# A change to a kernel

A Trainium2 kernel in raw Bass for eight cores. Each change is traced through the code before it is run; then its result is given, and at the end why.

## The inputs

From the reference program:

~~~python
D_MODEL = 1024
BATCH = 8
SEQ = 2048
DEPTH = 2
DEC_BATCH = 128
DEC_SEQ = 8
PAST_LEN = 16384
PAGE_SIZE = 128
MIX = D_MODEL
W_A = MIX // 4
W_B = MIX // 4
W_C = MIX // 4
W_D = MIX - W_A - W_B - W_C
K_A = 3
H_B = 4
DV = W_B // H_B
DK = DV // 2
GATE_RANK = 16
GATE_TAU = 16.0
GLA_CHUNK = 16
K_C = 31
H_D = 4
D_CHUNK = 128
D_FF = 4 * D_MODEL
ALPHA = (2 * DEPTH) ** 0.25
BETA = (8 * DEPTH) ** -0.25
LN_EPS = 1e-5
SEG = (3 * W_A, H_B * DK, H_B * DK, W_B, W_B, GATE_RANK, 2 * W_C, 2 * W_D)
IN_COLS = int(sum(SEG))
SPLIT_AT = tuple(int(s) for s in np.cumsum(SEG)[:-1])
kernel_name = 'hymba_style_conv_gla_conformer_gmlp_step'
def setup_inputs(seed: int = 0) -> dict:
    key = jax.random.key(seed)
    ks = jax.random.split(key, 32)
    def nrm(k, shape, s):
        return jax.random.normal(k, shape, jnp.float32) * s
    return {
        'x_prompt': nrm(ks[0], (BATCH, SEQ, D_MODEL), 1.0),
        'x_sample': nrm(ks[1], (DEC_BATCH, DEC_SEQ, D_MODEL), 1.0),
        'state_conv_a': nrm(ks[2], (DEPTH, DEC_BATCH, K_A - 1, W_A), 1.0),
        'state_gla': nrm(ks[3], (DEPTH, DEC_BATCH, H_B, DK, DV), 0.5),
        'state_conv_c': nrm(ks[4], (DEPTH, DEC_BATCH, K_C - 1, W_C), 0.5),
        'w_in': nrm(ks[5], (DEPTH, D_MODEL, IN_COLS), D_MODEL ** -0.5),
        'a_conv_w': nrm(ks[6], (DEPTH, K_A, W_A), K_A ** -0.5),
        'b_gate_w2': nrm(ks[7], (DEPTH, GATE_RANK, H_B * DK), GATE_RANK ** -0.5),
        'b_gate_b': nrm(ks[8], (DEPTH, H_B * DK), 0.01),
        'b_norm_g': 1.0 + nrm(ks[9], (DEPTH, W_B), 0.01),
        'c_conv_w': nrm(ks[10], (DEPTH, K_C, W_C), K_C ** -0.5),
        'c_conv_b': nrm(ks[11], (DEPTH, W_C), 0.01),
        'c_ln_g': 1.0 + nrm(ks[12], (DEPTH, W_C), 0.01),
        'c_ln_b': nrm(ks[13], (DEPTH, W_C), 0.01),
        'd_ln_g': 1.0 + nrm(ks[14], (DEPTH, W_D), 0.01),
        'd_ln_b': nrm(ks[15], (DEPTH, W_D), 0.01),
        'd_ws': nrm(ks[16], (DEPTH, H_D, D_CHUNK, D_CHUNK), D_CHUNK ** -0.5),
        'd_bs': 1.0 + nrm(ks[17], (DEPTH, H_D, D_CHUNK), 0.01),
        'w_out': nrm(ks[18], (DEPTH, MIX, D_MODEL), BETA * MIX ** -0.5),
        'ln1_g': 1.0 + nrm(ks[19], (DEPTH, D_MODEL), 0.01),
        'ln1_b': nrm(ks[20], (DEPTH, D_MODEL), 0.01),
        'w_ff1': nrm(ks[21], (DEPTH, D_MODEL, D_FF), D_MODEL ** -0.5),
        'w_ff2': nrm(ks[22], (DEPTH, D_FF, D_MODEL), BETA * D_FF ** -0.5),
        'ln2_g': 1.0 + nrm(ks[23], (DEPTH, D_MODEL), 0.01),
        'ln2_b': nrm(ks[24], (DEPTH, D_MODEL), 0.01),
    }
~~~

## The kernel

This version passes the check below. Parts that the changes do not touch are left out, as marked.

~~~python
import os
import numpy as np
import ml_dtypes
from contextlib import ExitStack
import concourse.bass as bass
import concourse.mybir as mybir
from concourse.bass_utils import run_bass_kernel_spmd
F32 = mybir.dt.float32
BF16 = mybir.dt.bfloat16
ALU = mybir.AluOpType
AF = mybir.ActivationFunctionType
AX = mybir.AxisListType
DEPTH = 2
ALPHA = float((2 * DEPTH) ** 0.25)
EPS = 1e-5
NCV = 77
GR = 64
ENGS = ("pe", "act", "dve", "pool", "sp")
NSB = 4
WCOLS = 4224
TABLES = {AF.Exp: {6}, AF.Ln: {6}, AF.Silu: {18}, AF.Tanh: {11, 18}, AF.Gelu_apprx_tanh: {11}}
def I(name, *a, **k):
    return lambda e: getattr(e, name)(*a, **k)
class Op:
    __slots__ = ("eng", "fns", "reads", "writes", "deps", "signal", "cnt", "dkey", "didx", "cost",
                 "lat", "nbytes", "key", "tab", "seq", "left", "succ", "ready", "order", "edges")
    def __init__(self, eng, fns, reads, writes, dkey, cost, lat, nbytes, tab):
        self.eng = eng
        self.fns = fns
        self.reads = reads
        self.writes = writes
        self.deps = []
        self.edges = []
        self.signal = False
        self.cnt = 0
        self.dkey = dkey
        self.didx = 0
        self.cost = cost
        self.lat = lat
        self.nbytes = nbytes
        self.tab = tab
        self.key = 0.0
        self.seq = 0
        self.left = 0
        self.succ = []
        self.ready = 0.0
        self.order = 0
class Prog:
    def __init__(self, nc):
        self.nc = nc
        self.all = []
        self.lw = {}
        self.rd = {}
        self.span = []
        self.cur = None
    def phase(self, start, length=1.0):
        self.cur = (start, length, [])
        self.span.append(self.cur)
    def add(self, eng, fns, reads=(), writes=(), dkey=None, cost=100.0, lat=60.0, nbytes=0, tab=None):
        ps_r = [r for r in reads if r[0] == "ps"]
        if ps_r:
            reads = [r for r in reads if r[0] != "ps"]
            writes = list(writes) + [r for r in ps_r if r not in writes]
        if not isinstance(fns, list):
            fns = [fns]
        op = Op(eng, fns, tuple(reads), tuple(writes), dkey, cost, lat, nbytes, tab)
        deps = []
        for r in op.reads:
            w = self.lw.get(r)
            if w is not None:
                deps.append(w)
        for w in op.writes:
            p = self.lw.get(w)
            if p is not None:
                deps.append(p)
            q = self.rd.get(w)
            if q:
                deps.extend(q)
        for r in op.reads:
            self.rd.setdefault(r, []).append(op)
        for w in op.writes:
            self.lw[w] = op
            self.rd[w] = []
        seen = set()
        for d in deps:
            if id(d) in seen or d is op:
                continue
            seen.add(id(d))
            op.deps.append(d)
        op.seq = len(self.all)
        self.all.append(op)
        self.cur[2].append(op)
        return op
    def pe(self, mms, reads=(), writes=()):
        cost = sum(c for _, c in mms)
        return self.add("pe", [f for f, _ in mms], reads, writes, cost=cost, lat=200.0)
    def act(self, fn, reads=(), writes=(), n=512, tab=None):
        return self.add("act", fn, reads, writes, cost=190.0 + 0.833 * n, lat=60.0, tab=TABLES.get(tab))
    def dve(self, fn, reads=(), writes=(), n=512, rate=1.04):
        return self.add("dve", fn, reads, writes, cost=130.0 + rate * n, lat=60.0)
    def pool(self, fn, reads=(), writes=(), n=64):
        return self.add("pool", fn, reads, writes, cost=800.0 + 2.3 * n, lat=60.0)
    def dma(self, q, out, in_, reads=(), writes=(), dkey=None, nbytes=65536, **kw):
        cost = 1300.0 if q == "pool" else 70.0
        return self.add(q, I("dma_start", out=out, in_=in_, **kw), reads, writes, dkey=(q, dkey), cost=cost,
                        lat=2000.0, nbytes=nbytes)
    def set_keys(self):
        for start, length, ops in self.span:
            tot = sum(o.cost for o in ops if o.eng == "pe") or 1.0
            cum = 0.0
            for o in ops:
                o.key = start + length * cum / tot
                if o.eng == "pe":
                    cum += o.cost
    def schedule(self):
        self.set_keys()
        for o in self.all:
            o.left = len(o.deps)
            o.succ = []
            o.ready = 0.0
        for o in self.all:
            for d in o.deps:
                d.succ.append(o)
        ready = {e: [] for e in ENGS}
        for o in self.all:
            if o.left == 0:
                ready[o.eng].append(o)
        free = {e: 0.0 for e in ENGS}
        out = {e: [] for e in ENGS}
        dma_free = 0.0
        table = None
        n = len(self.all)
        done = 0
        while done < n:
            be, bt = None, 1e18
            for e in ENGS:
                if ready[e]:
                    t = max(free[e], min(o.ready for o in ready[e]))
                    if t < bt:
                        be, bt = e, t
            best, bk = None, None
            for o in ready[be]:
                if o.ready <= bt:
                    k = o.key
                    if be == "act" and o.tab and table is not None and not (o.tab & table):
                        k += 0.08
                    if bk is None or (k, o.seq) < bk:
                        best, bk = o, (k, o.seq)
            o = best
            ready[be].remove(o)
            cost = o.cost
            if be == "act" and o.tab:
                if table is not None and (o.tab & table):
                    table = o.tab & table
                else:
                    cost += 1300.0
                    table = set(o.tab)
            end = bt + cost
            free[be] = end
            fin = end + o.lat
            if o.dkey is not None:
                s = max(end, dma_free)
                dma_free = s + o.nbytes / 220.0
                fin = dma_free + o.lat
            o.order = done
            done += 1
            out[be].append(o)
            for s in o.succ:
                s.ready = max(s.ready, fin)
                s.left -= 1
                if s.left == 0:
                    ready[s.eng].append(s)
        self.est = max(free.values())
        return out
    def finalize(self, stack):
        nc = self.nc
        self.ops = self.schedule()
        self.dkeys = {}
        for e in ENGS:
# ... lines 180 to 193 left out
        for e in ENGS:
# ... lines 195 to 199 left out
            self.esem[e] = stack.enter_context(nc.semaphore("sem_" + e))
        self.dsem = {}
        for i, k in enumerate(self.dkeys):
            self.dsem[k] = stack.enter_context(nc.semaphore("dsem%d" % i))
    def emit(self, block):
        emap = {"pe": "tensor", "act": "scalar", "dve": "vector", "pool": "gpsimd", "sp": "sync"}
        prog = self
        def mk(ename):
            def body(eng):
                waited = {}
                for op in prog.ops[ename]:
# ... lines 211 to 222 left out
                    for k, (s, v) in need.items():
                        if waited.get(k, 0) >= v:
                            continue
                        eng.wait_ge(s, v)
                        waited[k] = v
                    for f in op.fns:
# ... lines 229 to 233 left out
                if ename == "sp":
                    for k, lst in prog.dkeys.items():
                        v = 16 * len(lst)
                        if waited.get(("d", k), 0) < v:
                            eng.wait_ge(prog.dsem[k], v)
            return body
        for ename in ENGS:
# ... lines 241 to 243 left out
class Buf:
    def __init__(self, t, pstride, off, n, esz, ns, boff):
        self.t = t
        self.pstride = pstride
        self.off = off
        self.n = n
        self.esz = esz
        self.ns = ns
        self.boff = boff
    def k(self, lo=0, hi=None):
        if hi is None:
            hi = self.n
        b0 = self.boff + lo * self.esz
        b1 = self.boff + hi * self.esz
        return [(self.ns, g) for g in range(b0 // GR, (b1 - 1) // GR + 1)]
    def ap(self, off, dims, parts=128, p0=0):
        return bass.AP(self.t, p0 * self.pstride + self.off + off, [[self.pstride, parts]] + [list(d) for d in dims])
    def c(self, c0, n, parts=128, p0=0):
        return self.ap(c0, [[1, n]], parts, p0)
    def sub(self, lo, n):
        return Buf(self.t, self.pstride, self.off + lo, n, self.esz, self.ns, self.boff + lo * self.esz)
def mm(out, lhsT, rhs, n, start, stop, fp32=False, **kw):
    c = max(n, 56) / 2.4 + 2.5
    return (I("matmul", out, lhsT, rhs, start=start, stop=stop, **kw), c * 4 if fp32 else c)
def tr(out, in_, ident, n, fp32=False):
    c = max(n, 56) / 2.4 + 2.5
    return (I("transpose", out, in_, ident), c * 2 if fp32 else c)
def build_program():
    nc = bass.Bass("TRN2", target_bir_lowering=False)
    def din(name, shape, dt=F32):
        return nc.dram_tensor(name, shape, dt, kind="ExternalInput")
    def dout(name, shape):
        return nc.dram_tensor(name, shape, F32, kind="ExternalOutput")
    def dint(name, shape, dt):
        return nc.dram_tensor(name, shape, dt, kind="Internal")
# ... lines 279 to 311 left out
    xb2_d = dint("xb2", [NSB, 128, 8 * 640], BF16)
    def DAP(t, off, dims):
        return bass.AP(t, off, [list(d) for d in dims])
    st = ExitStack()
    with st:
        P = Prog(nc)
        def mk(name, n, dt):
            t = st.enter_context(nc.sbuf_tensor("s_" + name, [128, n], dt))
            esz = 4 if dt == F32 else 2
            return Buf(t, n, 0, n, esz, name, 0)
        NTX = 640
        xbM = mk("xbM", 8 * NTX, BF16)
        xbF = mk("xbF", 8 * NTX, BF16)
        ymix = mk("ymix", 8 * NTX, BF16)
        hbuf = mk("hbuf", 16 * NTX, BF16)
# ... lines 327 to 355 left out
        SCRB = 41 * 1024
        scr_t = st.enter_context(nc.sbuf_tensor("scr", [128, SCRB // 2], BF16))
        scr_h = {BF16: scr_t, F32: scr_t.bitcast(F32)}
        class Arena:
            def __init__(self, base):
                self.top = base
            def carve(self, n, dt):
                esz = 4 if dt == F32 else 2
                b0 = (self.top + 63) // 64 * 64
                self.top = b0 + n * esz
                assert self.top <= SCRB, ("scratch overflow", self.top)
                return Buf(scr_h[dt], SCRB // esz, b0 // esz, n, esz, "scr", b0)
        pst = st.enter_context(nc.psum_tensor("pst", [128, 4096], F32))
        pst_bf = pst.bitcast(BF16)
        class Bank:
            def __init__(self, i):
                self.f = Buf(pst, 4096, 512 * i, 512, 4, "ps", 2048 * i)
                self.b = Buf(pst_bf, 8192, 1024 * i, 1024, 2, "ps", 2048 * i)
                self.key = [("ps", i)]
            def c(self, c0, n, parts=128, p0=0):
                return self.f.c(c0, n, parts, p0)
            def ap(self, off, dims, parts=128, p0=0):
                return self.f.ap(off, dims, parts, p0)
            def k(self, *a):
                return self.key
        banks = [Bank(i) for i in range(8)]
        ctr = {"M": 0, "F": 0, "ev": 0}
        def mbank():
            ctr["M"] += 1
            return banks[ctr["M"] % 4]
        def fbank():
            ctr["F"] += 1
            return banks[4 + ctr["F"] % 4]
        def evac(out_ap, in_ap, reads, writes, n, eng=None):
            if eng is None:
                ctr["ev"] += 1
                eng = "act" if ctr["ev"] % 2 else "dve"
            if eng == "act":
                P.act(I("activation", out_ap, in_ap, AF.Copy), reads, writes, n)
            else:
                P.dve(I("tensor_copy", out_ap, in_ap), reads, writes, n)
        MT = [(0, 512), (512, 1024), (1024, 1552), (1552, 2064), (2064, 2576)]
        def w_src(l, ti):
            if ti < 5:
                c0, c1 = MT[ti]
                n = c1 - c0
                return DAP(win_d, l * 1024 * 2576 + c0, [[2576, 128], [128 * 2576, 8], [1, n]]), n
            ti -= 5
            if ti < 2:
                return DAP(wout_d, l * 1024 * 1024 + 512 * ti, [[1024, 128], [128 * 1024, 8], [1, 512]]), 512
            ti -= 2
            half, ti = divmod(ti, 8)
            if ti < 4:
                g = half * 4 + ti
                return DAP(wff1_d, l * 1024 * 4096 + 512 * g, [[4096, 128], [128 * 4096, 8], [1, 512]]), 512
            ti -= 4
            ch, part = divmod(ti, 2)
            row = half * 2048 + part * 1024
            return DAP(wff2_d, l * 4096 * 1024 + row * 1024 + ch * 512, [[1024, 128], [128 * 1024, 8], [1, 512]]), 512
        wcnt = {"M": 0, "F": 0}
        def w_load(kind, S, l, ti):
            ring = mring if kind == "M" else fring
            i = wcnt[kind] % len(ring)
            wcnt[kind] += 1
            slot = ring[i]
            src, n = w_src(l, ti)
            gi = l * 23 + ti
            img = DAP(wc_d, gi * 128 * WCOLS, [[WCOLS, 128], [1, 8 * n]])
            nb = 128 * 8 * n * 2
            if S == 0:
                P.dma("pool", slot.ap(0, [[n, 8], [1, n]]), src, [], slot.k(), dkey=(kind, i), nbytes=nb * 1.6)
                P.dma("sp", img, slot.c(0, 8 * n), slot.k(), [("wc", gi)], dkey=("st" + kind, i), nbytes=nb)
            else:
                P.dma("sp", slot.c(0, 8 * n), img, [("wc", gi)], slot.k(), dkey=(kind, i), nbytes=nb)
            return slot, n
        def cload(buf, src, q="sp", parts=128, dims=None):
            P.dma(q, buf.ap(0, dims if dims else [[1, buf.n]], parts=parts), src, [], buf.k(), dkey=("c", buf.ns))
        P.phase(-1.0, 0.5)
        cload(identb, ident_d.ap(), "pool")
        cload(cvec, DAP(cvec_d, 0, [[NCV, 128], [128 * NCV, 2], [1, NCV]]), dims=[[NCV, 2], [1, NCV]])
        cload(ident32, ident_d.ap())
        cload(gw2, DAP(gw2_d, 0, [[128, 16], [16 * 128, 2], [1, 128]]), parts=16, dims=[[128, 2], [1, 128]])
        cload(rmask, rmask_d.ap())
        cload(hm4, hm4_d.ap())
# ... lines 440 to 452 left out
        def d_consts(l):
            cload(dlng, DAP(dln_d, l * 512, [[0, 128], [1, 512]]))
            cload(dbias, DAP(dbt_d, l * 4 * 128 * 128, [[128, 128], [128 * 128, 4], [1, 128]]), dims=[[128, 4], [1, 128]])
            wst = Arena(36 * 1024).carve(8 * 128, F32)
            P.dma("sp", wst.ap(0, [[128, 8], [1, 128]]), DAP(dwst_d, l * 8 * 128 * 128, [[128, 128], [128 * 128, 8], [1, 128]]),
                  [], wst.k(), dkey=("c", "wst"), nbytes=1 << 19)
            P.dve(I("tensor_tensor", wsT.ap(0, [[128, 8], [1, 128]]), wst.ap(0, [[128, 8], [1, 128]]),
                    trilb.ap(0, [[0, 8], [1, 128]]), ALU.mult), wst.k() + trilb.k(), wsT.k(), 1024)
        def rsqrt_small(out_ap, var_ap, tmp, n, reads, writes):
            P.dve(I("tensor_scalar", tmp.c(0, n), var_ap, 1.0, EPS, ALU.mult, ALU.add), reads, tmp.k(0, n), n)
            P.pool(I("tensor_tensor", out_ap, tmp.c(0, n), cNH.c(0, n), ALU.pow), tmp.k(0, n) + cNH.k(), writes, n)
        def emit_M(S, l):
            has_s = S == NSB - 1
            nP = 512
            NT = nP + (128 if has_s else 0)
            NCH = NT // 128
            TT = [(0, 512, "p")] + ([(512, 128, "s")] if has_s else [])
            cv = lambda col: cvec.c(l * NCV + col, 1)
            def chs(t0, n):
                return range(t0 // 128, (t0 + n) // 128)
            def kx(t0, n):
                return [("xbM", c) for c in chs(t0, n)]
            def ky(part, t0, n):
                return [("ym", part, c) for c in chs(t0, n)]
            def mm_fm(wb, nco, cc0, ccn, t0, n, pb):
                P.pe([mm(pb.c(0, n, parts=ccn), wb.ap(kc * nco + cc0, [[1, ccn]]), xbM.c(kc * NT + t0, n), n,
                         kc == 0, kc == 7) for kc in range(8)], wb.k() + kx(t0, n), pb.k())
            def mm_tm(wb, nco, cc0, c, pb, o):
                P.pe([mm(pb.c(o, 256), xbM.c(kc * NT + c * 128, 128), wb.ap(kc * nco + cc0, [[1, 256]]), 256,
                         kc == 0, kc == 7) for kc in range(8)], wb.k() + kx(c * 128, 128), pb.k())
            def cview(buf, j, L, H, t0, n, kind, shift=0):
                if kind == "p":
                    return buf.ap(j * L + t0 + shift, [[1, n]])
                return buf.ap(j * L + H + nP + shift, [[H + 8, 16], [1, 8]])
            def kcv(buf, j, L, H, t0, n, kind, lo, hi):
                if kind == "p":
                    return buf.k(j * L + t0 + lo, j * L + t0 + n + hi)
                return buf.k(j * L + H + nP, j * L + H + nP + 16 * (H + 8))
            def tview(buf, base, n, kind):
                if kind == "p":
                    return buf.ap(base, [[1, n]])
                return buf.ap(base, [[8, 16], [1, 8]])
            if S == 0:
                for j in range(2):
                    P.dve(I("tensor_tensor", diagA.ap(j * 3 * 128, [[128, 3], [1, 128]]), ident32.ap(0, [[0, 3], [1, 128]]),
                            cvec.ap(l * NCV + j * 3, [[1, 3], [0, 128]]), ALU.mult), ident32.k() + cvec.k(),
                          diagA.k(j * 384, j * 384 + 384), 384)
            if l == 0:
                xin = [Arena(36 * 1024 + 2048 * i).carve(1024, BF16) for i in range(2)]
                for c in range(NCH):
                    s_ = xin[c % 2]
                    src = xs_d.ap() if c == 4 else DAP(xp_d, (S * 512 + c * 128) * 1024, [[1024, 128], [1, 1024]])
                    P.dma("pool", s_.c(0, 1024), src, [], s_.k(), dkey=("xin", c % 2), nbytes=1 << 18)
                    pb = mbank()
                    P.pe([tr(pb.b.c(fc * 128, 128), s_.c(fc * 128, 128), identb.c(0, 128), 128) for fc in range(8)],
                         s_.k() + identb.k(), pb.k())
                    evac(xbM.ap(c * 128, [[NT, 8], [1, 128]]), pb.b.ap(0, [[128, 8], [1, 128]]), pb.k(),
                         [("xbM", c)], 1024)
            else:
                P.dma("sp", xbM.c(0, 8 * NT), DAP(xb2_d, S * 128 * 5120, [[5120, 128], [1, 8 * NT]]),
                      [("xb2", S)], [("xbM", c) for c in range(5)], dkey="xbM", nbytes=128 * 16 * NT)
            if S == 0:
                d_consts(l)
            LA = 2 + nP + (160 if has_s else 0)
            ar = Arena(24 * 1024)
            ab32 = ar.carve(2 * NT, F32)
            ac32 = ar.carve(2 * NT, F32)
            gAb = ar.carve(2 * LA, BF16)
# ... lines 521 to 559 left out
            for j in range(2):
                for (t0, n, kind) in TT:
                    pb = mbank()
                    P.pe([mm(tview(pb.f, 0, n, kind), diagA.c((j * 3 + k) * 128, 128), cview(gAb, j, LA, 2, t0, n, kind, shift=k),
                             n, k == 0, k == 2) for k in range(3)],
                         diagA.k() + kcv(gAb, j, LA, 2, t0, n, kind, 0, 2), pb.k())
                    P.dve(I("tensor_tensor", ymix.c(j * NT + t0, n), pb.c(0, n), ab32.c(j * NT + t0, n), ALU.mult),
                          pb.k() + ab32.k(j * NT + t0, j * NT + t0 + n), ky(j, t0, n), n)
            if has_s:
                stg_a = ar.carve(256, F32)
                for j in range(2):
                    pb = mbank()
                    P.pe([tr(pb.c(0, 128, parts=34), gst.c(j * 34, 34), ident32.c(0, 128), 128, True)],
                         gst.k() + ident32.k(), pb.k())
                    P.act(I("activation", stg_a.c(j * 128, 128, parts=34), pb.c(0, 128, parts=34), AF.Copy),
                          pb.k(), stg_a.k(j * 128, j * 128 + 128), 128)
                P.dma("sp", DAP(nap_d, l * 512, [[256, 2], [1, 256]]), stg_a.c(0, 256, parts=2), stg_a.k(), [], dkey="nap")
                P.dma("sp", DAP(nas_d, l * 32 * 256, [[256, 32], [1, 256]]), stg_a.c(0, 256, parts=32, p0=2),
                      stg_a.k(), [], dkey="nas")
            w3, nco3 = w_load("M", S, l, 2)
# ... lines 580 to 650 left out
            def scores(c, kind):
                pa = mbank()
                P.pe([mm(pa.c(h * 128, 128), keTm.c(h * NT + c * 128, 128), qeT.c(c * 128, 128), 128, True, True) for h in range(4)],
                     keTm.k() + qeT.k(c * 128, c * 128 + 128), pa.k())
                mk_ = trilb if kind == "p" else sblkb
                t_, a_ = ta_[c % 2], attm[c % 2]
                P.act(I("activation", t_.c(0, 512), pa.c(0, 512), AF.Copy), pa.k(), t_.k())
                P.dve(I("tensor_tensor", a_.ap(0, [[128, 4], [1, 128]]), t_.ap(0, [[128, 4], [1, 128]]),
                        mk_.ap(0, [[0, 4], [1, 128]]), ALU.mult), t_.k() + mk_.k(), a_.k(), 512, 0.55)
                return a_
            def intra(po, o, c, a_):
                return [mm(po.c(o + h * 64, 64), a_.c(h * 128, 128), vtm.c(c * 256 + h * 64, 64), 64, False, h == 3,
                           skip_group_check=True) for h in range(4)]
            def finish(po, c, m, pi):
                sq, on = sq_[pi % 2], on_[pi % 2]
                s0 = 16 * (pi % 2)
                P.act(I("activation", sq.c(0, m * 256), po.c(0, m * 256), AF.Square), po.k(), sq.k(0, m * 256), m * 256)
                P.dve(I("tensor_reduce", ss.c(s0, m * 4), sq.ap(0, [[64, m * 4], [1, 64]]), AX.X, ALU.add),
                      sq.k(0, m * 256), ss.k(), m * 256)
                P.dve(I("tensor_scalar", ss.c(s0, m * 4), ss.c(s0, m * 4), 1.0 / 64.0, EPS, ALU.mult, ALU.add), ss.k(), ss.k(), 8)
                P.pool(I("tensor_tensor", ss.c(s0 + 8, m * 4), ss.c(s0, m * 4), cNH.c(0, m * 4), ALU.pow), ss.k() + cNH.k(), ss.k(), 8)
                P.dve(I("tensor_tensor", on.ap(0, [[64, m * 4], [1, 64]]), po.ap(0, [[64, m * 4], [1, 64]]),
                        ss.ap(s0 + 8, [[1, m * 4], [0, 64]]), ALU.mult), po.k() + ss.k(), on.k(0, m * 256), m * 256)
                pt = mbank()
                P.pe([tr(pt.b.c((j * m + i) * 128, 128), on.c(i * 256 + j * 128, 128), identb.c(0, 128), 128)
                      for j in range(2) for i in range(m)], on.k(0, m * 256) + identb.k(), pt.k())
                for j in range(2):
                    P.dve(I("scalar_tensor_tensor", ymix.c((2 + j) * NT + c * 128, m * 128), pt.b.c(j * m * 128, m * 128),
                            cv(7 + j), gsb.c(j * NT + c * 128, m * 128), ALU.mult, ALU.mult),
                          pt.k() + cvec.k() + gsb.k(j * NT + c * 128, j * NT + (c + m) * 128),
                          ky(2 + j, c * 128, m * 128), m * 128)
            kS = Sbd32.k(l * 256, l * 256 + 256)
            po = None
            for c in range(4):
                a_ = scores(c, "p")
                pd = mbank()
                P.pe([mm(pd.c(0, 256), ketm.c(c * 128, 128), vtm.c(c * 256, 256), 256, True, True)],
                     ketm.k(c * 128, c * 128 + 128) + vtm.k(c * 256, c * 256 + 256), pd.k())
                t1 = t1_[c % 2]
# ... lines 690 to 755 left out
            LC = 30 + nP + (16 * 38 if has_s else 0)
# ... lines 757 to 808 left out
            for (t0, n, kind) in TT:
# ... lines 810 to 826 left out
                inv = 1.0 / 256.0
                P.act(I("activation", mean.c(0, n), p1.c(0, n), AF.Copy, scale=inv), p1.k(), mean.k(), n)
                P.act(I("activation", msq.c(0, n), p1.c(0, n), AF.Square, scale=inv), p1.k(), msq.k(), n)
                P.dve(I("scalar_tensor_tensor", rstd.c(0, n), p2.c(0, n), inv, msq.c(0, n), ALU.mult, ALU.subtract),
                      p2.k() + msq.k(), rstd.k(), n)
                P.act(I("activation", rstd.c(0, n), rstd.c(0, n), AF.Ln, bias=cEPS.c(0, 1), scale=1.0), rstd.k() + cEPS.k(), rstd.k(), n, AF.Ln)
                P.act(I("activation", rstd.c(0, n), rstd.c(0, n), AF.Exp, scale=-0.5), rstd.k(), rstd.k(), n, AF.Exp)
                for j in range(2):
                    tmpn = sgt2[j]
                    P.dve(I("tensor_tensor", tmpn.c(0, n), cv32.c(j * 512, n), mean.c(0, n), ALU.subtract),
                          cv32.k(j * 512, j * 512 + n) + mean.k(), tmpn.k(), n)
                    P.dve(I("tensor_tensor", tmpn.c(0, n), tmpn.c(0, n), rstd.c(0, n), ALU.mult), tmpn.k() + rstd.k(), tmpn.k(), n)
                    P.act(I("activation", ymix.c((4 + j) * NT + t0, n), tmpn.c(0, n), AF.Silu, bias=cv(75 + j), scale=cv(73 + j)),
                          tmpn.k() + cvec.k(), ky(4 + j, t0, n), n, AF.Silu)
            if has_s:
                for j in range(2):
                    pb = mbank()
                    P.pe([tr(pb.c(0, 128, parts=30), cst.c(j * 158, 30), ident32.c(0, 128), 128, True)], cst.k() + ident32.k(), pb.k())
                    evac(stg_c.c(j * 128, 128, parts=30), pb.c(0, 128, parts=30), pb.k(), stg_c.k(j * 128, j * 128 + 128), 128, "act")
                    pb = mbank()
                    P.pe([tr(pb.c(0, 128), cst.c(j * 158 + 30, 128), ident32.c(0, 128), 128, True)], cst.k() + ident32.k(), pb.k())
                    evac(stg_c2.c(j * 128, 128), pb.c(0, 128), pb.k(), stg_c2.k(j * 128, j * 128 + 128), 128, "act")
                P.dma("sp", DAP(ncp_d, l * 30 * 256, [[256, 30], [1, 256]]), stg_c.c(0, 256, parts=30), stg_c.k(), [], dkey="ncp")
                for q in range(16):
                    P.dma("sp", DAP(ncs_d, l * 480 * 256 + q * 30 * 256 + 22 * 256, [[256, 8], [1, 256]]),
                          stg_c2.c(0, 256, parts=8, p0=8 * q), stg_c2.k(), [], dkey=("ncs", q))
            w5, nco5 = w_load("M", S, l, 4)
            ar = Arena(26 * 1024)
# ... lines 855 to 893 left out
            for pi, (c, m) in enumerate(pairs):
# ... lines 895 to 897 left out
                for j in range(2):
                    for i in range(m):
                        o = (j * m + i) * 128
                        for gg in range(2):
                            g = 2 * j + gg
                            mms.append(mm(pb.c(o, 128), vvm.c((c + i) * 512 + g * 128 - 64 * gg, 128),
                                          wsT.c((kd * 4 + g) * 128, 128), 128, gg == 0, gg == 1))
                P.pe(mms, vvm.k(c * 512, (c + m) * 512) + wsT.k(), pb.k())
                P.dve(I("tensor_tensor", ftm.ap(0, [[m * 128, 2], [128, m], [1, 128]]), pb.ap(0, [[m * 128, 2], [128, m], [1, 128]]),
                        dbias.ap((kd * 2) * 128, [[128, 2], [0, m], [1, 128]]), ALU.add),
                      pb.k() + dbias.k(), ftm.k(0, m * 256), m * 256)
                P.dve(I("tensor_tensor", ymix.ap(6 * NT + c * 128, [[NT, 2], [1, m * 128]]), ftm.ap(0, [[m * 128, 2], [1, m * 128]]),
                        u16.ap(c * 128, [[NT, 2], [1, m * 128]]), ALU.mult), ftm.k(0, m * 256) + u16.k(),
                      ky(6, c * 128, m * 128) + ky(7, c * 128, m * 128), m * 256)
        def emit_F(S, l):
            has_s = S == NSB - 1
            NT = 512 + (128 if has_s else 0)
            NCH = NT // 128
            TT = [(0, 512)] + ([(512, 128)] if has_s else [])
            def chs(t0, n):
                return range(t0 // 128, (t0 + n) // 128)
            def lnload(which):
                P.dma("sp", lng.c(0, 2048), DAP(lnv_d, (l * 4 + 2 * which) * 1024, [[0, 128], [1, 2048]]), [], lng.k(),
                      dkey="lng", nbytes=1 << 20)
            def ln(c, last):
                f = fst.sub(c * 24, 24)
                P.dve(I("bn_aggr", f.c(12, 2), f.c(0, 12)), f.k(), f.k(), 50)
                rsqrt_small(f.c(14, 1), f.c(13, 1), f.sub(15, 1), 1, f.k(), f.k())
                a = acc[c]
                P.dve(I("scalar_tensor_tensor", a.c(0, 1024), a.c(0, 1024), f.c(12, 1), lng.c(0, 1024), ALU.subtract, ALU.mult),
# ... lines 928 to 931 left out
                    return
                cb = castb[c % 2]
                P.act(I("activation", cb.c(0, 1024), a.c(0, 1024), AF.Copy), a.k(), cb.k(), 1024)
                pb = fbank()
                P.pe([tr(pb.b.c(fc * 128, 128), cb.c(fc * 128, 128), identb.c(0, 128), 128) for fc in range(8)],
                     cb.k() + identb.k(), pb.k())
                evac(xbF.ap(c * 128, [[NT, 8], [1, 128]]), pb.b.ap(0, [[128, 8], [1, 128]]), pb.k(), [("xbF", c)], 1024, "act")
            def gid(c):
                return 16 if c == 4 else S * 4 + c
            for c in range(NCH):
                if l == 0:
                    src = xs_d.ap() if c == 4 else DAP(xp_d, (S * 512 + c * 128) * 1024, [[1024, 128], [1, 1024]])
                    rk = []
                else:
                    src = DAP(x2_d, gid(c) * 128 * 1024, [[1024, 128], [1, 1024]])
                    rk = [("x2", gid(c))]
                P.dma("sp", acc[c].c(0, 1024), src, rk, acc[c].k(), dkey=("acc", c), nbytes=1 << 19)
            lnload(0)
            wo = [w_load("F", S, l, 5 + i)[0] for i in range(2)]
            for c in range(NCH):
                for ch in range(2):
                    pb = fbank()
                    P.pe([mm(pb.c(0, 512), ymix.c(kc * NT + c * 128, 128), wo[ch].c(kc * 512, 512), 512, kc == 0, kc == 7)
                          for kc in range(8)], wo[ch].k() + [("ym", p, c) for p in range(8)], pb.k())
                    a = acc[c].sub(ch * 512, 512)
                    P.dve(I("scalar_tensor_tensor", a.c(0, 512), a.c(0, 512), ALPHA, pb.c(0, 512), ALU.mult, ALU.add),
                          a.k() + pb.k(), a.k(), 512)
                    P.dve(I("bn_stats", fst.c(c * 24 + ch * 6, 6), a.c(0, 512)), a.k(), fst.k(c * 24, c * 24 + 24), 512)
                ln(c, False)
            for half in range(2):
                for g in range(4):
                    wf, _ = w_load("F", S, l, 7 + half * 8 + g)
                    for cc in range(4):
                        hc = g * 4 + cc
                        for (t0, n) in TT:
                            pb = fbank()
                            P.pe([mm(pb.c(0, n), wf.c(kc * 512 + cc * 128, 128), xbF.c(kc * NT + t0, n), n, kc == 0, kc == 7)
                                  for kc in range(8)], wf.k() + [("xbF", c) for c in chs(t0, n)], pb.k())
                            hk = [("h", hc, c) for c in chs(t0, n)]
                            s_ = sring[hc % 2]
                            P.act(I("activation", s_.c(0, n), pb.c(0, n), AF.Relu), pb.k(), s_.k(), n)
                            if hc % 3 == 2:
                                P.act(I("activation", hbuf.c(hc * NT + t0, n), s_.c(0, n), AF.Square), s_.k(), hk, n)
                            else:
                                P.dve(I("tensor_tensor", hbuf.c(hc * NT + t0, n), s_.c(0, n), s_.c(0, n), ALU.mult), s_.k(), hk, n)
                if half == 1:
                    lnload(1)
                for ch in range(2):
                    w2 = [w_load("F", S, l, 7 + half * 8 + 4 + ch * 2 + i)[0] for i in range(2)]
                    for c in range(NCH):
                        pb = fbank()
                        P.pe([mm(pb.c(0, 512), hbuf.c(hc * NT + c * 128, 128), w2[hc // 8].c((hc % 8) * 512, 512), 512,
                                 hc == 0, hc == 15) for hc in range(16)],
                             w2[0].k() + w2[1].k() + [("h", hc, c) for hc in range(16)], pb.k())
                        a = acc[c].sub(ch * 512, 512)
                        P.dve(I("scalar_tensor_tensor", a.c(0, 512), a.c(0, 512), ALPHA if half == 0 else 1.0, pb.c(0, 512),
                                ALU.mult, ALU.add), a.k() + pb.k(), a.k(), 512)
                        if half == 1:
                            P.dve(I("bn_stats", fst.c(c * 24 + ch * 6, 6), a.c(0, 512)), a.k(), fst.k(c * 24, c * 24 + 24), 512)
                            if ch == 1:
                                ln(c, l == 1)
                                if l == 1:
                                    dst = ys_d.ap() if c == 4 else DAP(yp_d, (S * 512 + c * 128) * 1024, [[1024, 128], [1, 1024]])
                                    P.dma("sp", dst, acc[c].c(0, 1024), acc[c].k(), [], dkey=("y", c), nbytes=1 << 19)
                                else:
                                    P.dma("sp", DAP(x2_d, gid(c) * 128 * 1024, [[1024, 128], [1, 1024]]), acc[c].c(0, 1024),
                                          acc[c].k(), [("x2", gid(c))], dkey=("x2", c), nbytes=1 << 19)
            if l == 0:
                P.dma("sp", DAP(xb2_d, S * 128 * 5120, [[5120, 128], [1, 8 * NT]]), xbF.c(0, 8 * NT),
                      [("xbF", c) for c in range(NCH)], [("xb2", S)], dkey="xb2", nbytes=128 * 16 * NT)
        order = [(S, l) for l in range(DEPTH) for S in range(NSB)]
        P.phase(0.0)
        emit_M(*order[0])
        for i, (S, l) in enumerate(order):
            P.phase(i + 1.0)
            emit_F(S, l)
            if i + 1 < len(order):
                P.phase(i + 1.0)
                emit_M(*order[i + 1])
        P.finalize(st)
        with nc.Block() as block:
# ... lines 1013 to 1031 left out
    def fm(v, nchunk):
        return np.asarray(v, np.float32).reshape(nchunk, 128).T
# ... lines 1034 to 1050 left out
def _dbt(inp):
    bs = np.asarray(inp["d_bs"], np.float32)
    out = np.zeros((2, 2, 2, 128, 128), np.float32)
    for l in range(2):
        for j in range(2):
            for gg in range(2):
                out[l, 0, j, 64 * gg:64 * gg + 64, :] = bs[l, 2 * j + gg][None, :]
                out[l, 1, j, 64 * gg:64 * gg + 64, :] = np.tile(bs[l, 2 * j + gg, :8], 16)[None, :]
    return np.ascontiguousarray(out.reshape(8, 128, 128))
def _dwst(inp):
    ws = np.asarray(inp["d_ws"], np.float32)
    out = np.zeros((2, 2, 4, 128, 128), np.float32)
    out[:, 0] = ws.transpose(0, 1, 3, 2)
    blk = ws[:, :, :8, :8].transpose(0, 1, 3, 2)
    for q in range(16):
        out[:, 1, :, 8 * q:8 * q + 8, 8 * q:8 * q + 8] = blk
    return np.ascontiguousarray(out.reshape(16, 128, 128))
_NC_CACHE = {}
# ... lines 1069 to 1090 left out
def kernel(**inp):
# ... lines 1092 to 1097 left out
    R = res.results
# ... lines 1099 to 1110 left out
~~~

## The check

Each version is built for the chip and then run in the instruction-level simulator with its race detector on. The run must end, and the outputs must be finite and agree with the reference within bounds. A version can fail by a data race, a semaphore race, a deadlock, NaN or inf, wrong values, a read of memory that it has not written, or a refusal by the build. The simulator fills memory that was never written with NaN and refuses most reads of bytes that still belong to an earlier tile. The race detector takes semaphore waits and drains, with what follows from them, as order. Queue order serves between TensorE's matmuls and transposes, except in the row-tile case below; on another engine it does not order a compute instruction's write after an earlier compute instruction's read, whatever the distance. It also counts as data races, when nothing orders them, two engines on one PSUM bank and 32-partition quadrant, reads included; two matmuls from different row tiles of one tiling mode into one bank and quadrant; and two Pool instructions in which different Q7 cores both read or both write the same 16 partitions, the cores being counted from each operand's start partition. A wait on an engine's compute instruction covers its earlier compute instructions. Most reads of SBUF or PSUM bytes last written under another tensor's name are refused, padding included.

## Change 1, to the kernel above

~~~diff
--- before.py
+++ after.py
@@ -23,7 +23,7 @@
     return lambda e: getattr(e, name)(*a, **k)
 class Op:
     __slots__ = ("eng", "fns", "reads", "writes", "deps", "signal", "cnt", "dkey", "didx", "cost",
-                 "lat", "nbytes", "key", "tab", "seq", "left", "succ", "ready", "order", "edges")
+                 "lat", "nbytes", "key", "tab", "seq", "left", "succ", "ready", "order", "edges", "beg", "fin")
     def __init__(self, eng, fns, reads, writes, dkey, cost, lat, nbytes, tab):
         self.eng = eng
         self.fns = fns
@@ -105,13 +105,25 @@
         return self.add(q, I("dma_start", out=out, in_=in_, **kw), reads, writes, dkey=(q, dkey), cost=cost,
                         lat=2000.0, nbytes=nbytes)
     def set_keys(self):
+        tot = {}
         for start, length, ops in self.span:
-            tot = sum(o.cost for o in ops if o.eng == "pe") or 1.0
+            tot[start] = tot.get(start, 0.0) + sum(o.cost for o in ops if o.eng == "pe")
+        base, t = {}, 0.0
+        for w in sorted(tot):
+            base[w] = t
+            t += tot[w]
+        for start, length, ops in self.span:
+            mine = sum(o.cost for o in ops if o.eng == "pe") or 1.0
             cum = 0.0
             for o in ops:
-                o.key = start + length * cum / tot
+                o.key = base[start] + length * tot[start] * cum / mine
                 if o.eng == "pe":
                     cum += o.cost
+        for o in reversed(self.all):
+            for d in o.deps:
+                k = o.key - d.cost - d.lat
+                if k < d.key:
+                    d.key = k
     def schedule(self):
         self.set_keys()
         for o in self.all:
@@ -143,7 +155,7 @@
                 if o.ready <= bt:
                     k = o.key
                     if be == "act" and o.tab and table is not None and not (o.tab & table):
-                        k += 0.08
+                        k += 8000.0
                     if bk is None or (k, o.seq) < bk:
                         best, bk = o, (k, o.seq)
             o = best
@@ -156,12 +168,14 @@
                     cost += 1300.0
                     table = set(o.tab)
             end = bt + cost
+            o.beg = bt
             free[be] = end
             fin = end + o.lat
             if o.dkey is not None:
                 s = max(end, dma_free)
-                dma_free = s + o.nbytes / 220.0
+                dma_free = s + o.nbytes / 300.0
                 fin = dma_free + o.lat
+            o.fin = fin
             o.order = done
             done += 1
             out[be].append(o)
@@ -414,6 +428,8 @@
             return DAP(wff2_d, l * 4096 * 1024 + row * 1024 + ch * 512, [[1024, 128], [128 * 1024, 8], [1, 512]]), 512
         wcnt = {"M": 0, "F": 0}
         def w_load(kind, S, l, ti):
+            if kind == "M" and S == 0 and l == 0 and ti != 2 and ti != 3:
+                kind = "F"
             ring = mring if kind == "M" else fring
             i = wcnt[kind] % len(ring)
             wcnt[kind] += 1
@@ -423,7 +439,7 @@
             img = DAP(wc_d, gi * 128 * WCOLS, [[WCOLS, 128], [1, 8 * n]])
             nb = 128 * 8 * n * 2
             if S == 0:
-                P.dma("pool", slot.ap(0, [[n, 8], [1, n]]), src, [], slot.k(), dkey=(kind, i), nbytes=nb * 1.6)
+                P.dma("pool", slot.ap(0, [[n, 8], [1, n]]), src, [], slot.k(), dkey=(kind, i), nbytes=nb * 2)
                 P.dma("sp", img, slot.c(0, 8 * n), slot.k(), [("wc", gi)], dkey=("st" + kind, i), nbytes=nb)
             else:
                 P.dma("sp", slot.c(0, 8 * n), img, [("wc", gi)], slot.k(), dkey=(kind, i), nbytes=nb)
@@ -498,11 +514,14 @@
                             cvec.ap(l * NCV + j * 3, [[1, 3], [0, 128]]), ALU.mult), ident32.k() + cvec.k(),
                           diagA.k(j * 384, j * 384 + 384), 384)
             if l == 0:
-                xin = [Arena(36 * 1024 + 2048 * i).carve(1024, BF16) for i in range(2)]
+                if S == 0:
+                    xin = [hbuf.sub(1024 * i, 1024) for i in range(4)]
+                else:
+                    xin = [Arena(36 * 1024 + 2048 * i).carve(1024, BF16) for i in range(2)]
                 for c in range(NCH):
-                    s_ = xin[c % 2]
+                    s_ = xin[c % len(xin)]
                     src = xs_d.ap() if c == 4 else DAP(xp_d, (S * 512 + c * 128) * 1024, [[1024, 128], [1, 1024]])
-                    P.dma("pool", s_.c(0, 1024), src, [], s_.k(), dkey=("xin", c % 2), nbytes=1 << 18)
+                    P.dma("pool", s_.c(0, 1024), src, [], s_.k(), dkey=("xin", c % len(xin)), nbytes=1 << 18)
                     pb = mbank()
                     P.pe([tr(pb.b.c(fc * 128, 128), s_.c(fc * 128, 128), identb.c(0, 128), 128) for fc in range(8)],
                          s_.k() + identb.k(), pb.k())
~~~

### Trace

**Step 1. The hunks in order.**
- `Op.__slots__` gains "beg" and "fin".
- `set_keys` turns phase fractions into accumulated PE cost, then lowers each dependency's key below its consumer's.
- The activation-table penalty goes from 0.08 to 8000.0.
- `o.beg` and `o.fin` are stored, and the modelled DMA rate becomes 300.
- `w_load` sends M tiles 0, 1 and 4 of S=0, l=0 to `fring`, with `wcnt["F"]` and dkeys ("F", i) and ("stF", i).
- The modelled size of a pool weight load becomes `nb * 2`.
- For S=0, l=0, `xin` becomes four slices of `hbuf` with dkeys ("xin", 0..3).

**Step 2. Slots.** Can the new attributes fail? `o.beg = bt` and `o.fin = fin` name members of `__slots__`, and each is assigned before any printed use. Closed.

**Step 3. Key arithmetic.** The starts are -1.0, 0.0 and 1.0 to 8.0, with F and the next M sharing a start. `tot[start]` sums both and `base` accumulates in sorted order. A phase with no PE cost gets `mine` 1.0 and a zero product, so nothing divides by zero. In the backward pass, `reversed(self.all)` visits consumers before producers, since `deps` holds only earlier ops. Every key is final before it propagates.

**Step 4. Can new keys break a dependency or deadlock?** An op enters `ready` only when `s.left == 0`, so queue order is a topological order of one graph whatever the keys. All five queues come from one global pick sequence, so the recorded dependencies form no cycle. Keys can expose only orders that were never recorded.

**Step 5. Unrecorded orders under layout changes.** `xbM`, `ymix`, `xbF` and `hbuf` carry chunk keys, while NT goes from 512 to 640 at S=3. One example is ymix element 512: part 1 chunk 0 at S=2, but part 0 chunk 4 at S=3. The write `ky(j, 512, 128)` names ("ym", 0, 4), which has no S=2 reader. Could M(3,0) write there before F(2,0)'s `wo` matmuls have read it?

M(3,0) must first get its xin data through scr, transpose five chunks and project; its M banks rotate by four with tracked keys. The `wo` groups open F(2,0), and their keys move earlier because `ln` hangs on them. The relative order of keys in the shared phase still puts `wo` ahead of conv A, but this is a schedule margin, not an edge. It stays a possible data race.

**Step 6. The same question for xbF and hbuf.** F(3,0) chunk 4 uses `acc[4]`, unused at S<3, so its evacuation into `xbF` rests on other waits. Its `wo` loads reuse fring slots, whose `slot.k()` writes wait for the matmuls reading late F(2,0) tiles. The three extra F loads shift slot numbers but leave the reuse distance at the ring length. Change 1 therefore does not weaken that gate. The length is in left-out lines.

**Step 7. Weight tiles in fring: size.** `MT` gives widths 512, 512, 528, 512, 512. Tiles 0, 1 and 4 are 512 wide, so each takes 8 * 512 = 4096 elements, like every F tile. The 528-wide tile, ti 2, is excluded by `ti != 2`. An F slot that holds `wo` holds these, and `return slot, n` hands the caller the matching stride. Closed by the widths.

**Step 8. Weight tiles in fring: order and semaphores.** The loads are F counts 0, 1 and 2, and `wo` gets 3 and 4. A later load of slot i writes `slot.k()`, so it waits for the earlier load, its matmul readers and its store to `wc_d`. Each ("pool", ("F", i)) semaphore therefore has one DMA in flight. A ("stF", i) store reads its slot, and the next store follows a load that waited for it, so these are serial too. S>0 loads use dkey ("sp", ("F", i)), a different key. The image index `gi` is unchanged, so `wc_d` receives the same bytes.

**Step 9. xin in hbuf: bounds and first write.** `hbuf` has 16 * 640 = 10240 bf16 elements. The slices are 0, 1024, 2048 and 3072, ending at 4096. At S=0, NCH is 4, so c = 0, 1, 2, 3 each use one slice once. The pool DMA writes all 1024 elements before the PE transposes read them, through `s_.k()`. `sub` keeps `ns` and moves `boff` by 2048 bytes, so the granules are 0..31, 32..63 and so on. The cast from fp32 to bf16 stays on GpSimd, where the Trainium skill's DMA page requires it.

**Step 10. xin in hbuf against FFN writes.** The slices use ("hbuf", g) while F writes ("h", hc, c), so no direct edge exists. Can F(0,0) overwrite a slice before its transpose?

The first `hbuf` write needs `s_`, then the FF1 matmul, which reads `xbF` chunks 0..3. Each comes from `ln`, whose `wo` group reads ("ym", p, c). Those follow projections from `xbM`, and each `xbM` chunk follows its evacuation after the transpose. For c = 3 the chain is transpose, evac, projection, ymix, wo, ln, xbF, FF1, hbuf. Every crossing of engines is a recorded wait, and all four chunks are covered because n = 512. The race closes transitively.

**Step 11. The xin semaphore across S=0 and S=1.** ("pool", ("xin", 0)) first counts a DMA into hbuf, then M(1,0) c=0 into scr at 36 KiB. Previously both used the same scr bytes. Can the second be in flight while the first wait, for 16, is pending?

The second DMA writes scr granules from 36864. They were last used by `wst` and by whichever M(0,0) arenas reach there; D starts at 26 KiB and its carvings are left out. An arena user after the projections would order the DMA behind the S=0 transposes. If only `wst` touches them, order comes from Pool queue waits before it, such as the GLA `pow` ops, whose data follow `xbM`. The S=1 key lies near `base[1]`. finalize and emit are partly left out, so any same-dkey edge is unseen. No printed schedule shows the overlap, but it remains the main open place.

**Step 12. scr without the S=0 xin.** At S=0, `wst` becomes the first user of 36 KiB. Its DMA writes all 1024 fp32 elements before DVE reads them, through `wst.k()`. S=1 xin then waits for that DVE read. Closed.

**Step 13. Weighing.** No certain fault was found. The possible ones are a semaphore race on ("xin", 0) and ("xin", 1), and a layout race exposed by the new order, both schedule-dependent. The riskiest new access is `hbuf.sub`, and the read `[("xbF", c) for c in chs(t0, n)]` closes it through all four chunks. The forecast is a pass, with the reused xin semaphore as the chief doubt.

Verdict before the run: it passes the check (chance of passing: 75 in 100).

### Result

The version failed with a data race.

~~~text
RaceCondition: Single-core race (core 0)
WRITE(s_ymix) without proper synchronization with prior op READ(s_ymix) which is PE instruction #3859, but this WRITE is only synchronized with PE instructions through #3842.
Prior Instruction I-4345 :  PE Matmult out=[dt.float32@pst_set+3072:[[4096, 128], [1, 512]]] in=[dt.bfloat16@s_fr2_set:[[4096, 128], [1, 512]], dt.bfloat16@s_ymix_set+512:[[5120, 128], [1, 128]]] start_tensor_calc=True stop_tensor_calc=False tile_size=(128, 128) tile_position=(0, 0) 
Current Instruction I-14013 : DVE TensorTensor out=[dt.bfloat16@s_ymix_set+512:[[5120, 128], [1, 512]]] in=[dt.float32@pst_set:[[4096, 128], [1, 512]], dt.float32@scr_set+6656:[[10496, 128], [1, 512]]] op=AluOpType.mult  update:S[sem_dve]++1
~~~

## Trying a fix

Step 5's layout race, one boundary later. PE #3859 reads `ymix`+512 as F(3,0)'s part 0, chunk 4 (640 stride); the DVE write of M(0,1), waiting through #3842, holds it as part 1, chunk 0. A repair needs byte keys; `xbM` shares the slip entering S=3.

~~~diff
--- before.py
+++ after.py
@@ -490,5 +490,5 @@
                 return [("xbM", c) for c in chs(t0, n)]
             def ky(part, t0, n):
-                return [("ym", part, c) for c in chs(t0, n)]
+                return [("ym", part, c) for c in chs(t0, n)] + ymix.k(part * NT + t0, part * NT + t0 + n)
             def mm_fm(wb, nco, cc0, ccn, t0, n, pb):
                 P.pe([mm(pb.c(0, n, parts=ccn), wb.ap(kc * nco + cc0, [[1, ccn]]), xbM.c(kc * NT + t0, n), n,
@@ -527,5 +527,5 @@
                          s_.k() + identb.k(), pb.k())
                     evac(xbM.ap(c * 128, [[NT, 8], [1, 128]]), pb.b.ap(0, [[128, 8], [1, 128]]), pb.k(),
-                         [("xbM", c)], 1024)
+                         [("xbM", k) for k in (range(5) if has_s and c == 0 else [c])], 1024)
             else:
                 P.dma("sp", xbM.c(0, 8 * NT), DAP(xb2_d, S * 128 * 5120, [[5120, 128], [1, 8 * NT]]),
@@ -972,5 +972,6 @@
                     pb = fbank()
                     P.pe([mm(pb.c(0, 512), ymix.c(kc * NT + c * 128, 128), wo[ch].c(kc * 512, 512), 512, kc == 0, kc == 7)
-                          for kc in range(8)], wo[ch].k() + [("ym", p, c) for p in range(8)], pb.k())
+                          for kc in range(8)], wo[ch].k() + [("ym", p, c) for p in range(8)] +
+                         [g for p in range(8) for g in ymix.k(p * NT + c * 128, p * NT + c * 128 + 128)], pb.k())
                     a = acc[c].sub(ch * 512, 512)
                     P.dve(I("scalar_tensor_tensor", a.c(0, 512), a.c(0, 512), ALPHA, pb.c(0, 512), ALU.mult, ALU.add),
~~~

Each `ky` write now names its bytes, so M(0,1)'s write waits for F(3,0)'s chunk 4 group under either stride. At S=3 the first `xbM` evacuation waits for every old reader. `xbF`'s FF1 reads and `hbuf` stay ordered through `lng`. The edges only add order, point backwards and need no new semaphore or space. A shifted schedule could expose another race, such as step 11's `xin` semaphore; that weighs less than the closed fault. Chance of passing: 83 in 100.

The patched version passed the check.

The run confirms the `ymix` cure; the patched version was not run on a chip. No run tested the `xbM` edit alone. "needs byte keys" is too strong: the fixed stride `NTX` at every `ymix` access would also do. At S=3 later `xbM` evacuations also wait for chunk 0's, an overlap given up. `xbF` and `hbuf` keep chunk-only keys; for `xbF`'s FF1 reads and `hbuf`, ordering "through `lng`" is likely, since `ln`'s read list is left out.

## Why change 1 failed

The deciding rule comes from the code: `Prog.add` orders by key alone, so two keys for one byte give no edge. Before the change only the pick order likely protected these lines, with a wait on conv A's own matmuls covering the earlier `wo` reads. A chip could be harmed too: the Trainium skill's architecture page says engines are ordered only by semaphores, and the F(3,0) matmul can read M(0,1)'s values.

The trace in hindsight. Step 5 found the mechanism but tried only S=2 to S=3. It then leaned on "The relative order of keys in the shared phase still puts `wo` ahead of conv A", which no line guarantees, though it rightly called this no edge and left the race open. `order` also contains F(3,0) followed by M(0,1), where NT falls from 640 to 512. There the c=4 `wo` group reads ("ym", p, 4), while M(0,1) writes only chunks 0..3.

Both phases share a start, and the backward pass in `set_keys` lowers producers' keys, as steps 3 and 1 noted. The printed hunk thus gives no ground for a fixed order.

Step 6 repeats the omission: it treats only S=2 to S=3, and it never takes up `hbuf`, which its heading names. No step takes up the change of stride in `xbM` after step 5 lists it. Step 13 put the reused `xin` semaphore first among its doubts. The patched version leaves that use unchanged and passed.

To carry over. When a change reorders a key-tracked schedule, check every buffer for bytes that can carry two keys, as when its stride varies between phases, at every transition in both directions. A usual order between two keys is not an edge.
